# A change to a kernel

A Trainium2 kernel in Tile. Each change is traced through the code before it is run; then its result is given, and at the end why.

## The inputs

From the reference program:

~~~python
D_MODEL = 1024
BATCH = 1
SEQ = 1024
DEPTH = 2
DEC_BATCH = 1
DEC_SEQ = 256
PAST_LEN = 128
GRID_W = 64
HEAD_DIM = 64
N_Q_HEADS = 8
N_KV_HEADS = 2
Q_PER_KV = N_Q_HEADS // N_KV_HEADS
Q_WIDTH = N_Q_HEADS * HEAD_DIM
KV_WIDTH = N_KV_HEADS * HEAD_DIM
SG_GROUPS = 8
SG_GROUP_DIM = 64
SG_WIDTH = SG_GROUPS * SG_GROUP_DIM
CHUNK = 128
Q_BLOCK = 128
D_FF = 2048
CONV_W = 3
ROPE_THETA = 10000.0
EPS = 1e-6
IN_WIDTH = Q_WIDTH + 2 * KV_WIDTH + 2 * SG_WIDTH + 2 * D_MODEL
kernel_name = "hybrid_gqa_gmlp_convffn_encoder"
_drawn_inputs = setup_inputs
def setup_inputs(seed: int = 0) -> dict:
    key = jax.random.key(seed)
    ks = jax.random.split(key, 20)
    f32 = jnp.float32
    def nrm(k, shape, fan_in):
        return jax.random.normal(k, shape, f32) * (fan_in ** -0.5)
    def gain(k, shape):
        return 1.0 + 0.02 * jax.random.normal(k, shape, f32)
    return {
        "x_prompt": jax.random.normal(ks[0], (BATCH, SEQ, D_MODEL), f32),
        "x_sample": jax.random.normal(ks[1], (DEC_BATCH, DEC_SEQ, D_MODEL), f32),
        "attn_norm_g": gain(ks[2], (DEPTH, D_MODEL)),
        "w_in": nrm(ks[3], (DEPTH, D_MODEL, IN_WIDTH), D_MODEL),
        "q_norm_g": gain(ks[4], (DEPTH, HEAD_DIM)),
        "k_norm_g": gain(ks[5], (DEPTH, HEAD_DIM)),
        "sg_norm_g": gain(ks[6], (DEPTH, SG_WIDTH)),
        "sg_w": nrm(ks[7], (DEPTH, SG_GROUPS, CHUNK, CHUNK), CHUNK),
        "sg_b": gain(ks[8], (DEPTH, SG_GROUPS, CHUNK)),
        "w_branch_a": nrm(ks[9], (DEPTH, Q_WIDTH, D_MODEL), Q_WIDTH),
        "w_branch_b": nrm(ks[10], (DEPTH, SG_WIDTH, D_MODEL), SG_WIDTH),
        "w_mix_out": nrm(ks[11], (DEPTH, D_MODEL, D_MODEL), D_MODEL),
        "ffn_norm_g": gain(ks[12], (DEPTH, D_MODEL)),
        "w_up": nrm(ks[13], (DEPTH, D_MODEL, 2 * D_FF), D_MODEL),
        "conv_w": nrm(ks[14], (DEPTH, CONV_W, 2 * D_FF), CONV_W),
        "conv_b": 0.02 * jax.random.normal(ks[15], (DEPTH, 2 * D_FF), f32),
        "w_down": nrm(ks[16], (DEPTH, D_FF, D_MODEL), D_FF),
        "final_norm_g": gain(ks[17], (D_MODEL,)),
    }
def setup_inputs(seed=0):
    import zlib
    import numpy as np
    out = dict(_drawn_inputs(seed))
    spreads = {}
    factors = {'attn_norm_g': 2.934,
     'q_norm_g': 8.0,
     'k_norm_g': 8.0,
     'sg_norm_g': 5.447,
     'sg_b': 5.84,
     'ffn_norm_g': 2.788,
     'conv_b': 2.707,
     'final_norm_g': 2.871}
    for name, (base, spread) in spreads.items():
        noise = np.random.default_rng([zlib.crc32(name.encode()), seed]).standard_normal(out[name].shape)
        drawn = base * np.exp(spread * noise) if base else spread * noise
        out[name] = __import__('jax').numpy.asarray(drawn.astype(out[name].dtype))
    for name, factor in factors.items():
        out[name] = (out[name] * factor).astype(out[name].dtype)
    return out
~~~

## The kernel

This version passes the check below. Parts that the changes do not touch are left out, as marked.

~~~python
import math
from contextlib import ExitStack
import numpy as np
import concourse.bass as bass
import concourse.tile as tile
from concourse import mybir
from concourse._compat import with_exitstack
from concourse.masks import make_identity
F32 = mybir.dt.float32
F32R = mybir.dt.float32r
AF = mybir.ActivationFunctionType
ALU = mybir.AluOpType
AX = mybir.AxisListType
P = 128
D = 1024
S_P, S_S = 1024, 256
NT = S_P + S_S
DEPTH = 2
DFF = 2048
HD = 64
NH = 8
GRID_W = 64
EPS = 1e-6
GO = (0, 512, 1024)
GN = (512, 512, 256)
NTILE = NT // P
TILES_PER_LAYER = 94
CQ, CK, CV, CU, CVS, CGA, CGB = 0, 512, 640, 768, 1280, 1792, 2816
C_ATT, C_FFN, C_FIN, C_SG, C_CW, C_CB = 0, 16, 32, 40, 48, 48 + 192
NCV = 48 + 192 + 64
class FM:
    def __init__(self, alloc, nk, dt, name):
        self.nk, self.dt, self.name, self.alloc = nk, dt, name, alloc
        self.slots = [None, None, None]
    def per(self, g):
        return min(self.nk, 2 if g < 2 else 4)
    def make(self, g):
        if self.slots[g] is None:
            per = self.per(g)
            self.slots[g] = [
                self.alloc([P, per, GN[g]], self.dt, f"{self.name}_{g}_{i}")
                for i in range(self.nk // per)
            ]
        return self
    def slot(self, g, i):
        return self.slots[g][i]
    def ch(self, g, k):
        per = self.per(g)
        return self.slots[g][k // per][:, k % per, :]
    def tok(self, t, k):
# ... lines 51 to 56 stand in the diff
    ctx.enter_context(tc.manual_schedule())
# ... lines 58 to 72 stand in the diff
    nc.vector.memset(ones, 1.0)
    nhalf = cpool.tile([P, 16], F32, name="nhalf")
    nc.vector.memset(nhalf, -0.5)
    cv = cpool.tile([P, NCV], F32, name="cv")
    nc.sync.dma_start(out=cv, in_=cvec)
    class Weights:
        def __init__(self):
            self.nst = 0
            self.nsp = 0
            self.st = {}
            self.hl = {}
        def fetch(self, upto):
            while self.nst < min(upto, DEPTH * TILES_PER_LAYER):
                t = stpool.tile([P, 1024], F32, name=f"st{self.nst}", tag="st")
# ... lines 87 to 89 left out
        def ensure(self, upto):
            while self.nsp < min(upto, DEPTH * TILES_PER_LAYER):
                i = self.nsp
                self.fetch(i + 1)
                st = self.st.pop(i)
                hi = wpool.tile([P, 1024], F32R, name=f"wh{i}", tag="w")
                lo = wpool.tile([P, 1024], F32R, name=f"wl{i}", tag="w")
                nc.scalar.copy(out=hi, in_=st)
                nc.gpsimd.tensor_tensor(out=lo, in0=st, in1=hi.bitcast(F32), op=ALU.subtract)
                self.hl[i] = (hi, lo)
                self.nsp += 1
                self.fetch(i + 4)
        def __getitem__(self, i):
            return self.hl[i]
    W = Weights()
    def wk(i, j, n):
        hi, lo = W[i]
        return hi[:, j * n : (j + 1) * n], lo[:, j * n : (j + 1) * n]
    def mm3(out, whi, wlo, mhi, mlo, start, stop):
        nc.tensor.matmul(out=out, lhsT=whi, rhs=mhi, start=start, stop=False)
        nc.tensor.matmul(out=out, lhsT=whi, rhs=mlo, start=False, stop=False)
        nc.tensor.matmul(out=out, lhsT=wlo, rhs=mhi, start=False, stop=stop)
    def split_hi(out, in_):
        nc.scalar.copy(out=out, in_=in_)
    def split_lo(out, in_, hi, eng):
        eng.tensor_tensor(out=out, in0=in_, in1=hi.bitcast(F32), op=ALU.subtract)
    def rsqrt_small(dst, src, n):
        nc.gpsimd.tensor_tensor(out=dst, in0=src, in1=nhalf[:, :n], op=ALU.pow)
    deferred = []
    def pop_deferred():
        if deferred:
            deferred.pop(0)()
# ... lines 122 to 253 stand in the diff
            xs_dram = xT
# ... lines 255 to 268 stand in the diff
        sgb_t = mpool.tile([P, 4, P], F32, name="sgb_t", tag="m")
        nc.sync.dma_start(out=sgb_t, in_=sgb[l])
        W.ensure(wb0 + 4)
        vsn = []
# ... lines 273 to 288 stand in the diff
            v = smpool.tile([P, 1], F32, name="vv", tag="vv")
            nc.vector.tensor_scalar(
                out=v, in0=ss, scalar1=1.0 / 512, scalar2=EPS, op0=ALU.mult, op1=ALU.add
            )
            r = smpool.tile([P, 1], F32, name="vr", tag="vr")
            rsqrt_small(r, v, 1)
            nc.vector.tensor_scalar_mul(dst, dst, r)
        ushi, uslo = FM(salloc, 4, F32R, "ush"), FM(salloc, 4, F32R, "usl")
# ... lines 297 to 314 stand in the diff
                        rhs=sgw_t[:, c * 256 : (c + 1) * 256], start=True, stop=True,
                    )
# ... lines 317 to 325 left out
            nc.vector.tensor_tensor(out=gu, in0=gu, in1=gate, op=ALU.mult)
            for g in range(3):
                hi = ushi.ch(g, c)
# ... lines 329 to 362 stand in the diff
        rA, rB = [], []
        for i in range(2):
            r = mpool.tile([P, 2, 8, HD], F32, name=f"rope{i}", tag="m")
# ... lines 366 to 368 left out
            if i == 0:
                nc.vector.tensor_scalar_mul(r, r, 1.0 / math.sqrt(HD))
            nc.vector.tensor_tensor(
                out=r, in0=r, in1=gq.unsqueeze(2).to_broadcast([P, 2, 8, HD]), op=ALU.mult
# ... lines 373 to 383 stand in the diff
                out=ss[:, :nh], in_=sq.rearrange("p (h d) -> p h d", d=HD), axis=AX.X, op=ALU.add
            )
            nc.vector.tensor_scalar(
                out=ss[:, :nh], in0=ss[:, :nh], scalar1=1.0 / HD, scalar2=EPS, op0=ALU.mult, op1=ALU.add
# ... lines 388 to 396 left out
            for b in range(2):
                nc.vector.tensor_tensor(
                    out=o4[:, :, :, b], in0=s4[:, :, :, 1 - b],
                    in1=b4[:, :, b].unsqueeze(1).to_broadcast([P, nh, 2, 16]), op=ALU.mult,
# ... lines 401 to 408 stand in the diff
        kvi = wb0 + 28
        kP = [[salloc([P, 1024], F32R, f"kP{h}{j}") for j in range(2)] for h in range(2)]
        kS = salloc([P, 2, 2, 256], F32R, "kS")
        vT = [salloc([P, 4, 2, P], F32R, f"vT{j}") for j in range(3)]
        def kview(h, j, t):
            if t < 8:
# ... lines 415 to 429 stand in the diff
                nc.gpsimd.tensor_tensor(
                    out=kk[:, :, 1, j], in0=kr, in1=kk[:, :, 0, 0].bitcast(F32), op=ALU.subtract
# ... lines 432 to 438 stand in the diff
                        pst[:, (2 * h + j) * P : (2 * h + j + 1) * P],
                        kk[:, h, j].rearrange("p a d -> p (a d)").bitcast(F32), ident,
# ... lines 441 to 447 left out
            else:
                nc.scalar.copy(
# ... lines 450 to 509 stand in the diff
                self.nk = 1024 if t < 8 else 256
                self.p, self.m, self.s = [None, None], [None, None], [None, None]
                self.ps = [None, None]
# ... lines 513 to 519 stand in the diff
                        kk = kP[self.kv][j][:, o : o + w] if self.t < 8 else kS[:, self.kv, j]
                        nc.tensor.matmul(
                            out=ps[:, o : o + w], lhsT=qT[self.t][:, h], rhs=kk,
# ... lines 523 to 529 left out
            def expo(self, a):
                p = salloc([P, 1024], F32, "p")
                s = smpool.tile([P, 1], F32, name="sm", tag="sm")
                nc.scalar.activation(
                    out=p[:, : self.nk], in_=self.ps[a][:, : self.nk], func=AF.Exp, bias=self.m[a],
                    scale=1.0, accum_out=s,
                )
                self.p[a], self.s[a] = p, s
            def scale(self, a):
# ... lines 539 to 544 left out
            def transposes(self, a):
                nb = self.nk // P
                if self.pT is None:
                    self.pT = []
                    for b in range(0, nb, 4):
                        n = min(4, nb)
                        self.pT.append(
                            [salloc([P, n, 256], F32R, "pTh"), salloc([P, n, 256], F32R, "pTl")]
# ... lines 553 to 559 stand in the diff
                        )
                    hi = self.pT[b // 4][0][:, :, a * P : (a + 1) * P]
                    lo = self.pT[b // 4][1][:, :, a * P : (a + 1) * P]
                    nc.scalar.copy(out=hi, in_=ps[:, :n])
                    nc.vector.tensor_tensor(
                        out=lo, in0=ps[:, :n], in1=hi.bitcast(F32), op=ALU.subtract
                    )
            def pv(self):
# ... lines 568 to 574 stand in the diff
                    lhsT = vT[kt // 4][:, kt % 4, self.kv]
                    for j in range(2):
# ... lines 577 to 588 left out
                hi = ohi.tok(self.t, self.hp)
# ... lines 590 to 593 left out
        units = [Unit(t, hp) for t in torder for hp in range(4)]
        for a in range(2):
# ... lines 596 to 601 stand in the diff
                if nx is not None:
                    nx.scores(a)
                u.transposes(a)
                if nx is not None:
                    nx.expo(a)
                    nx.scale(a)
# ... lines 608 to 622 stand in the diff
            b = talloc([P, NT], F32, "tb_s")
# ... lines 624 to 755 stand in the diff
                up_g(j, ps, True)
                round_mid(acts.pop(j // 2 - 1), wi, x)
# ... lines 758 to 777 stand in the diff
    def cols(w, c0, n, ks):
        return w[ks, :, c0 : c0 + n].transpose(1, 0, 2).reshape(P, -1)
# ... lines 780 to 785 left out
    def branch(w, c):
        w4 = w.reshape(4, P, D)
        return np.concatenate([cols(w4, (c + j) * P, P, slice(0, 4)) for j in range(2)], axis=1)
# ... lines 789 to 796 left out
    for i in range(4):
        out.append(cols(w_in, CQ, 512, slice(2 * i, 2 * i + 2)))
    def rnd(w, r):
        wr = w.reshape(-1, P, D)[2 * r : 2 * r + 2]
# ... lines 801 to 810 stand in the diff
        if j >= 2 and j % 2 == 0:
            out.extend(rnd(wd, j // 2 - 1))
        out.append(kblock(wu, (16 + j) * P))
# ... lines 814 to 860 left out
def kernel(**inputs):
# ... lines 862 to 868 left out
    arrays, args = {}, []
    for name in _INS:
        arr = lay[name]
        arrays[f"in_{name}_dram"] = arr
        args.append(
            nc.dram_tensor(f"in_{name}_dram", arr.shape, mybir.dt.from_np(arr.dtype), kind="ExternalInput").ap()
# ... lines 875 to 884 left out
~~~

## The check

Each version is built for the chip and then run in the instruction-level simulator with its race detector on. The run must end, and the outputs must be finite and agree with the reference within bounds. A version can fail by a data race, a semaphore race, a deadlock, NaN or inf, wrong values, a read of memory that it has not written, or a refusal by the build. The simulator fills memory that was never written with NaN and refuses most reads of bytes that still belong to an earlier tile. Tile gives a tile its slot at its first write; tiles of one tag take their slots in the order in which the code first writes them, while other ready work may be reordered; a deadlock over slots is found when the kernel is built. The race detector takes semaphore waits and drains, with what follows from them, as order. Queue order serves between TensorE's matmuls and transposes, except in the row-tile case below; on another engine it does not order a compute instruction's write after an earlier compute instruction's read, whatever the distance. It also counts as data races, when nothing orders them, two engines on one PSUM bank and 32-partition quadrant, reads included; two matmuls from different row tiles of one tiling mode into one bank and quadrant; and two Pool instructions in which different Q7 cores both read or both write the same 16 partitions, the cores being counted from each operand's start partition. A wait on an engine's compute instruction covers its earlier compute instructions. Most reads of SBUF or PSUM bytes last written under another tensor's name are refused, padding included.

## Change 1, to the kernel above

~~~diff
--- before.py
+++ after.py
@@ -51,6 +51,13 @@
         g = min(t // 4, 2)
         o = t * P - GO[g]
         return self.ch(g, k)[:, o : o + P]
+class FMR:
+    def __init__(self, hi, lo):
+        self.h, self.l, self.n = hi, lo, 2 * len(hi)
+    def hi(self, k):
+        return self.h[k // 2][:, k % 2]
+    def lo(self, k):
+        return self.l[k // 2][:, k % 2]
 @with_exitstack
 def encoder_trunk(ctx, tc, xT, wts, sgw, sgb, cvec, qkg, rope, yT):
     nc = tc.nc
@@ -58,15 +65,21 @@
     cpool = ctx.enter_context(tc.tile_pool(name="cpool", bufs=1))
     wpool = ctx.enter_context(tc.tile_pool(name="wpool", bufs=8))
     stpool = ctx.enter_context(tc.tile_pool(name="stpool", bufs=3))
-    spool = ctx.enter_context(tc.tile_pool(name="spool", bufs=36))
+    spool = ctx.enter_context(tc.tile_pool(name="spool", bufs=35))
     tpool = ctx.enter_context(tc.tile_pool(name="tpool", bufs=4))
     mpool = ctx.enter_context(tc.tile_pool(name="mpool", bufs=2))
     smpool = ctx.enter_context(tc.tile_pool(name="smpool", bufs=8))
     dpool = ctx.enter_context(tc.tile_pool(name="dpool", bufs=1, space=bass.MemoryType.DRAM))
+    p2 = ctx.enter_context(tc.tile_pool(name="p2", bufs=2, space=bass.MemoryType.PSUM))
+    p1 = ctx.enter_context(tc.tile_pool(name="p1", bufs=4, space=bass.MemoryType.PSUM))
     def salloc(shape, dt, name):
         return spool.tile(shape, dt, name=name, tag="s")
     def talloc(shape, dt, name):
         return tpool.tile(shape, dt, name=name, tag="t")
+    def two():
+        return p2.tile([P, S_P], F32, name="two", tag="two")
+    def one():
+        return p1.tile([P, 512], F32, name="one", tag="one")
     ident = cpool.tile([P, P], F32, name="ident")
     make_identity(nc, ident)
     ones = cpool.tile([P, P], F32, name="ones")
@@ -122,132 +135,142 @@
     def flush_deferred():
         while deferred:
             deferred.pop(0)()
+    rstd_b = cpool.tile([P, NT], F32, name="rstd_b")
+    rstd_t = cpool.tile([P, 16], F32, name="rstd_t")
     class Norm:
-        def __init__(self, x, g, gcol, hhi, hlo, one, final=False):
-            self.x, self.g, self.gcol = x, g, gcol
-            self.hhi, self.hlo, self.one, self.final = hhi, hlo, one, final
-            self.n = GN[g]
-            self.nt = self.n // P
-            self.acc = None
-            self.tail = None
-        def square(self, i):
-            n = self.n
+        def __init__(self, x, gcol, hhi, hlo):
+            self.x, self.gcol, self.hhi, self.hlo = x, gcol, hhi, hlo
+            self.acc = {}
+        def pair(self, g, i):
+            n = GN[g]
+            if self.hhi is not None:
+                self.hhi.make(g)
+                self.hlo.make(g)
+                for k in (2 * i, 2 * i + 1):
+                    xs, hi = self.x.ch(g, k), self.hhi.ch(g, k)
+                    gk = cv[:, self.gcol + k : self.gcol + k + 1]
+                    nc.scalar.activation(out=hi, in_=xs, func=AF.Identity, scale=gk)
+                    nc.vector.scalar_tensor_tensor(
+                        out=self.hlo.ch(g, k), in0=xs, scalar=gk, in1=hi.bitcast(F32),
+                        op0=ALU.mult, op1=ALU.subtract,
+                    )
             sq = talloc([P, 2, n], F32, f"sq{i}")
-            if self.g < 2:
-                src = self.x.slot(self.g, i)
+            if g < 2:
+                src = self.x.slot(g, i)
             else:
                 src = self.x.slot(2, i // 2)[:, 2 * (i % 2) : 2 * (i % 2) + 2, :]
             nc.scalar.activation(out=sq, in_=src, func=AF.Square)
             if i == 0:
-                self.acc = sq
-            elif i < 3:
-                nc.gpsimd.tensor_tensor(out=self.acc, in0=self.acc, in1=sq, op=ALU.add)
+                self.acc[g] = sq
             else:
-                self.tail = sq
-        def stat(self):
-            ps = self.one.tile([P, 512], F32, name="ps_stat", tag="one")
-            for t in range(self.nt):
-                o = t * P
-                parts = [self.acc[:, 0], self.acc[:, 1], self.tail[:, 0], self.tail[:, 1]]
-                for j, a in enumerate(parts):
-                    nc.tensor.matmul(
-                        out=ps[:, t : t + 1], lhsT=a[:, o : o + P], rhs=ones[:, 0:1],
-                        start=(j == 0), stop=(j == 3),
-                    )
+                acc = self.acc[g]
+                nc.gpsimd.tensor_tensor(out=acc, in0=acc, in1=sq, op=ALU.add)
+                if i == 3:
+                    nc.gpsimd.tensor_tensor(out=acc[:, 0], in0=acc[:, 0], in1=acc[:, 1], op=ALU.add)
+        def stat(self, g):
+            nt = GN[g] // P
+            acc = self.acc.pop(g)
+            ps = one()
+            for t in range(nt):
+                nc.tensor.matmul(
+                    out=ps[:, t : t + 1], lhsT=acc[:, 0, t * P : (t + 1) * P], rhs=ones[:, 0:1],
+                    start=True, stop=True,
+                )
             v = smpool.tile([P, 4], F32, name="nv", tag="nv")
-            r = smpool.tile([P, 4], F32, name="nr", tag="nr")
-            nt = self.nt
             nc.vector.tensor_scalar(
                 out=v[:, :nt], in0=ps[:, :nt], scalar1=1.0 / D, scalar2=EPS,
                 op0=ALU.mult, op1=ALU.add,
             )
-            rsqrt_small(r[:, :nt], v[:, :nt], nt)
+            r = rstd_t[:, 4 * g : 4 * g + nt]
+            rsqrt_small(r, v[:, :nt], nt)
             self.diag = talloc([P, 4, P], F32, "diag")
             nc.vector.tensor_tensor(
                 out=self.diag[:, :nt], in0=ident.unsqueeze(1).to_broadcast([P, nt, P]),
-                in1=r[:, :nt].unsqueeze(2).to_broadcast([P, nt, P]), op=ALU.mult,
-            )
-        def apply(self):
-            n = self.n
-            pb = self.one.tile([P, 512], F32, name="ps_b", tag="one")
+                in1=r.unsqueeze(2).to_broadcast([P, nt, P]), op=ALU.mult,
+            )
+        def bcast(self, g):
+            n = GN[g]
+            ps = one()[:, :n]
             nc.tensor.matmul(
-                out=pb[:, :n], lhsT=ones, rhs=self.diag[:, : self.nt].rearrange("p a b -> p (a b)"),
+                out=ps, lhsT=ones, rhs=self.diag[:, : n // P].rearrange("p a b -> p (a b)"),
                 start=True, stop=True,
             )
-            per = 2 if self.g < 2 else 4
-            self.hhi.make(self.g)
-            if not self.final:
-                self.hlo.make(self.g)
+            nc.scalar.copy(out=rstd_b[:, GO[g] : GO[g] + n], in_=ps)
+        def finish(self, g, y):
+            per = self.x.per(g)
+            n = GN[g]
             for i in range(8 // per):
-                xs = self.x.slot(self.g, i)
-                ht = self.hhi.slot(self.g, i) if self.final else talloc([P, per, n], F32, "ht")
+                xs = self.x.slot(g, i)
                 for j in range(per):
                     k = i * per + j
                     nc.vector.scalar_tensor_tensor(
-                        out=ht[:, j], in0=xs[:, j], scalar=cv[:, self.gcol + k : self.gcol + k + 1],
-                        in1=pb[:, :n], op0=ALU.mult, op1=ALU.mult,
+                        out=xs[:, j], in0=xs[:, j], scalar=cv[:, self.gcol + k : self.gcol + k + 1],
+                        in1=rstd_b[:, GO[g] : GO[g] + n], op0=ALU.mult, op1=ALU.mult,
                     )
-                if self.final:
-                    o = i * per * P
-                    nc.sync.dma_start(
-                        out=yT[o : o + per * P, GO[self.g] : GO[self.g] + n].rearrange(
-                            "(c p) n -> p c n", p=P
-                        ),
-                        in_=ht,
-                    )
-                else:
-                    hi = self.hhi.slot(self.g, i)
-                    split_hi(hi, ht)
-                    split_lo(self.hlo.slot(self.g, i), ht, hi, nc.vector if i % 2 else nc.gpsimd)
-    def psum(name):
-        st = ExitStack()
-        big = st.enter_context(tc.tile_pool(name=name + "big", bufs=2, space=bass.MemoryType.PSUM))
-        one = st.enter_context(tc.tile_pool(name=name + "one", bufs=2, space=bass.MemoryType.PSUM))
-        return st, big, one
-    def bigtile(pool):
-        return pool.tile([P, 1536], F32, name="big", tag="big")
-    def onetile(pool):
-        return pool.tile([P, 512], F32, name="one", tag="one")
-    def feature_chunk(ps, wb, ahi, alo, nk, groups=(0, 1, 2)):
-        for g in groups:
-            out = ps[:, GO[g] : GO[g] + GN[g]]
-            for k in range(nk):
-                whi, wlo = wb(k)
-                mm3(out, whi, wlo, ahi.ch(g, k), alo.ch(g, k), k == 0, k == nk - 1)
-    def load_x(src, x):
+                o = i * per * P
+                nc.sync.dma_start(
+                    out=y[o : o + per * P, GO[g] : GO[g] + n].rearrange("(c p) n -> p c n", p=P),
+                    in_=xs,
+                )
+    def feature_group(ps, g, wb, ahi, alo, nk):
+        out = ps[0][:, GO[g] : GO[g] + GN[g]] if g < 2 else ps[1][:, : GN[2]]
+        for k in range(nk):
+            whi, wlo = wb(k)
+            mm3(out, whi, wlo, ahi.ch(g, k), alo.ch(g, k), k == 0, k == nk - 1)
+    def feature_chunk(wb, ahi, alo, nk):
+        ps = (two(), one())
         for g in range(3):
-            x.make(g)
-            per = 2 if g < 2 else 4
-            for i in range(8 // per):
-                nc.sync.dma_start(
-                    out=x.slot(g, i),
-                    in_=src[i * per * P : (i + 1) * per * P, GO[g] : GO[g] + GN[g]].rearrange(
-                        "(c p) n -> p c n", p=P
-                    ),
-                )
+            feature_group(ps, g, wb, ahi, alo, nk)
+        return ps
+    def times(out, ps, in1):
+        return [
+            lambda: nc.vector.tensor_tensor(out=out[:, :S_P], in0=ps[0], in1=in1[:, :S_P], op=ALU.mult),
+            lambda: nc.vector.tensor_tensor(
+                out=out[:, S_P:], in0=ps[1][:, :S_S], in1=in1[:, S_P:], op=ALU.mult
+            ),
+        ]
+    def run(fs):
+        for f in fs:
+            f()
+    def token_rows(ps, t, wi, per, n):
+        for k in range(8):
+            whi, wlo = wk(wi + k // per, k % per, n)
+            nc.tensor.matmul(out=ps, lhsT=hhi.tok(t, k), rhs=whi, start=(k == 0), stop=False)
+            nc.tensor.matmul(out=ps, lhsT=hhi.tok(t, k), rhs=wlo, start=False, stop=False)
+            nc.tensor.matmul(out=ps, lhsT=hlo.tok(t, k), rhs=whi, start=False, stop=(k == 7))
+            yield k
+    def move_x(src, dst, xx, g, load):
+        per = xx.per(g)
+        for i in range(8 // per):
+            d = (src if load else dst)[i * per * P : (i + 1) * per * P, GO[g] : GO[g] + GN[g]].rearrange(
+                "(c p) n -> p c n", p=P
+            )
+            if load:
+                nc.sync.dma_start(out=xx.slot(g, i), in_=d)
+            else:
+                nc.sync.dma_start(out=d, in_=xx.slot(g, i))
     x = FM(salloc, 8, F32, "x0")
-    st, big, one = psum("p0")
+    hhi, hlo = FM(salloc, 8, F32R, "hh0"), FM(salloc, 8, F32R, "hl0")
+    norm = Norm(x, C_ATT, hhi, hlo)
     for g in range(3):
         x.make(g)
-        per = 2 if g < 2 else 4
-        for i in range(8 // per):
-            nc.sync.dma_start(
-                out=x.slot(g, i),
-                in_=xT[i * per * P : (i + 1) * per * P, GO[g] : GO[g] + GN[g]].rearrange(
-                    "(c p) n -> p c n", p=P
-                ),
-            )
+        move_x(xT, None, x, g, True)
         if g == 0:
             W.fetch(3)
-    hhi, hlo = FM(salloc, 8, F32R, "hh0"), FM(salloc, 8, F32R, "hl0")
-    for g in range(3):
-        nm = Norm(x, g, C_ATT, hhi, hlo, one)
-        for i in range(4):
-            nm.square(i)
-        nm.stat()
-        nm.apply()
-        if g == 0:
-            W.ensure(4)
+    for i in range(4):
+        norm.pair(0, i)
+        W.ensure(i + 1)
+    todo = {}
+    for i in range(4):
+        todo[(0, i)] = [lambda i=i: norm.pair(1, i)]
+    todo[(0, 0)].append(lambda: norm.stat(0))
+    todo[(1, 0)] = [lambda: norm.bcast(0)]
+    for i in range(4):
+        todo[(2, i)] = [lambda i=i: norm.pair(2, i)]
+    todo[(1, 3)] = [lambda: norm.stat(1)]
+    todo[(2, 0)].append(lambda: norm.bcast(1))
+    todo[(4, 0)] = [lambda: norm.stat(2)]
+    todo[(5, 0)] = [lambda: norm.bcast(2)]
     for l in range(DEPTH):
         wb0 = l * TILES_PER_LAYER
         if l == 0:
@@ -255,14 +278,7 @@
         else:
             xs_dram = dpool.tile([D, NT], F32, name="xspill")
             for g in range(3):
-                per = 2 if g < 2 else 4
-                for i in range(8 // per):
-                    nc.sync.dma_start(
-                        out=xs_dram[i * per * P : (i + 1) * per * P, GO[g] : GO[g] + GN[g]].rearrange(
-                            "(c p) n -> p c n", p=P
-                        ),
-                        in_=x.slot(g, i),
-                    )
+                move_x(None, xs_dram, x, g, False)
         x = None
         sgw_t = mpool.tile([P, 1024], F32, name="sgw_t", tag="m")
         nc.sync.dma_start(out=sgw_t, in_=sgw[l])
@@ -273,16 +289,16 @@
         for t in range(NTILE):
             if t % 2 == 0:
                 vsn.append(salloc([P, 2, 512], F32, f"vsn{t}"))
-            ps = onetile(one)
-            for k in range(8):
-                whi, wlo = wk(wb0 + k // 2, k % 2, 512)
-                nc.tensor.matmul(out=ps, lhsT=hhi.tok(t, k), rhs=whi, start=(k == 0), stop=False)
-                nc.tensor.matmul(out=ps, lhsT=hhi.tok(t, k), rhs=wlo, start=False, stop=False)
-                nc.tensor.matmul(out=ps, lhsT=hlo.tok(t, k), rhs=whi, start=False, stop=(k == 7))
-                if t == NTILE - 1 and k % 2 == 1:
-                    W.ensure(wb0 + 4 + k // 2 + 1)
+            ps = one()
+            for k in token_rows(ps, t, wb0, 2, 512):
+                if k % 2 == 1:
+                    run(todo.pop((t, k // 2), []))
+                    if t == NTILE - 1:
+                        W.ensure(wb0 + 4 + k // 2 + 1)
             dst = vsn[t // 2][:, t % 2]
-            nc.scalar.activation(out=dst, in_=ps, func=AF.Gelu_apprx_tanh)
+            nc.scalar.activation(
+                out=dst, in_=ps, func=AF.Gelu_apprx_tanh, scale=rstd_t[:, t : t + 1]
+            )
             sq = talloc([P, 512], F32, "vsq")
             ss = smpool.tile([P, 1], F32, name="vss", tag="vss")
             nc.scalar.activation(out=sq, in_=dst, func=AF.Square, accum_out=ss)
@@ -297,18 +313,11 @@
         for g in range(3):
             ushi.make(g)
             uslo.make(g)
-        for c in range(4):
-            wi = wb0 + 4 + c
-            ps = bigtile(big)
-            feature_chunk(ps, lambda k: wk(wi, k, P), hhi, hlo, 8)
-            W.ensure(wi + 4)
-            gu = talloc([P, NT], F32, "gu")
-            nc.scalar.activation(out=gu, in_=ps[:, :NT], func=AF.Gelu_apprx_tanh)
+        def spatial(c, gu):
             gate = talloc([P, NT], F32, "gate")
             for tp in range(NTILE // 2):
-                pso = onetile(one)
+                pso = one()
                 for j in range(2):
-                    t = 2 * tp + j
                     nc.tensor.matmul(
                         out=pso[:, j * 256 : (j + 1) * 256],
                         lhsT=vsn[tp][:, j, c * P : (c + 1) * P],
@@ -329,34 +338,40 @@
                 src = gu[:, GO[g] : GO[g] + GN[g]]
                 split_hi(hi, src)
                 split_lo(uslo.ch(g, c), src, hi, nc.gpsimd)
+        for c in range(4):
+            wi = wb0 + 4 + c
+            ps = feature_chunk(lambda k: wk(wi, k, P), hhi, hlo, 8)
+            W.ensure(wi + 4)
+            gu = talloc([P, NT], F32, "gu")
+            run(times(gu, ps, rstd_b))
+            nc.scalar.activation(out=gu, in_=gu, func=AF.Gelu_apprx_tanh)
+            spatial(c, gu)
         tb_d, ga_d = [], []
         base = wb0 + 8
         for c in range(8):
             gbi = base + 3 * (c // 2) + (0 if c % 2 == 0 else 2)
             wbi = base + 3 * (c // 2) + 1
-            ps = bigtile(big)
-            feature_chunk(ps, lambda k: wk(gbi, k, P), hhi, hlo, 8)
+            ps = feature_chunk(lambda k: wk(gbi, k, P), hhi, hlo, 8)
             if c % 2 == 0:
                 W.ensure(gbi + 4)
             sg = talloc([P, NT], F32, "sgb")
-            nc.scalar.activation(out=sg, in_=ps[:, :NT], func=AF.Sigmoid)
-            ps2 = bigtile(big)
-            feature_chunk(ps2, lambda k: wk(wbi, (c % 2) * 4 + k, P), ushi, uslo, 4)
+            run(times(sg, ps, rstd_b))
+            nc.scalar.activation(out=sg, in_=sg, func=AF.Sigmoid)
+            ps = feature_chunk(lambda k: wk(wbi, (c % 2) * 4 + k, P), ushi, uslo, 4)
             if c % 2 == 1:
                 W.ensure(gbi + 4)
-            tb = talloc([P, NT], F32, "tb")
-            nc.vector.tensor_tensor(out=tb, in0=sg, in1=ps2[:, :NT], op=ALU.mult)
+            run(times(sg, ps, sg))
             d = dpool.tile([P, NT], F32, name=f"tbd{l}_{c}")
-            nc.sync.dma_start(out=d, in_=tb)
+            nc.sync.dma_start(out=d, in_=sg)
             tb_d.append(d)
         ushi = uslo = None
         base = wb0 + 20
         for c in range(8):
-            ps = bigtile(big)
-            feature_chunk(ps, lambda k: wk(base + c, k, P), hhi, hlo, 8)
+            ps = feature_chunk(lambda k: wk(base + c, k, P), hhi, hlo, 8)
             W.ensure(base + c + 4)
             sg = talloc([P, NT], F32, "sga")
-            nc.scalar.activation(out=sg, in_=ps[:, :NT], func=AF.Sigmoid)
+            run(times(sg, ps, rstd_b))
+            nc.scalar.activation(out=sg, in_=sg, func=AF.Sigmoid)
             d = dpool.tile([P, NT], F32, name=f"gad{l}_{c}")
             nc.sync.dma_start(out=d, in_=sg)
             ga_d.append(d)
@@ -373,11 +388,13 @@
             )
             rA.append(r[:, 0])
             rB.append(r[:, 1])
-        def norm_rope(src, nh, i, pos):
+        def norm_rope(src, nh, i, t):
             n = nh * HD
+            pos = t if t < 8 else t - 8
+            rx = rstd_t[:, t : t + 1]
             tmp = talloc([P, 1280], F32, "rt")
             sq, t1 = tmp[:, 0:n], tmp[:, 512 : 512 + n]
-            nc.scalar.activation(out=sq, in_=src, func=AF.Square)
+            nc.scalar.activation(out=sq, in_=src, func=AF.Square, scale=rx)
             ss = smpool.tile([P, 8], F32, name="qss", tag="qss")
             r = smpool.tile([P, 8], F32, name="qr", tag="qr")
             nc.vector.tensor_reduce(
@@ -401,8 +418,9 @@
                 )
             nc.gpsimd.tensor_tensor(out=t1, in0=t1, in1=sq, op=ALU.add)
             t3 = t1.rearrange("p (h d) -> p h d", d=HD)
-            nc.vector.tensor_tensor(
-                out=t3, in0=t3, in1=r[:, :nh].unsqueeze(2).to_broadcast([P, nh, HD]), op=ALU.mult
+            nc.vector.scalar_tensor_tensor(
+                out=t3, in0=t3, scalar=rx, in1=r[:, :nh].unsqueeze(2).to_broadcast([P, nh, HD]),
+                op0=ALU.mult, op1=ALU.mult,
             )
             return t3
         torder = (8, 9, 0, 1, 2, 3, 4, 5, 6, 7)
@@ -415,15 +433,16 @@
                 return kP[h][j][:, t * P : (t + 1) * P]
             return kS[:, h, j, (t - 8) * P : (t - 7) * P]
         def kv_post(t, ps):
-            pos = t if t < 8 else t - 8
+            rx = rstd_t[:, t : t + 1]
             v3 = ps[:, 128:256].rearrange("p (h d) -> p h d", d=HD)
             dst = vT[t // 4][:, t % 4]
-            nc.scalar.copy(out=dst[:, :, 0:HD], in_=v3)
-            nc.vector.tensor_tensor(
-                out=dst[:, :, HD:P], in0=v3, in1=dst[:, :, 0:HD].bitcast(F32), op=ALU.subtract
-            )
-            kr = norm_rope(ps[:, 0:128], 2, 1, pos)
-            kk = talloc([P, 2, 2, 2, HD], F32R, "kk")
+            kr = norm_rope(ps[:, 0:128], 2, 1, t)
+            nc.scalar.activation(out=dst[:, :, 0:HD], in_=v3, func=AF.Identity, scale=rx)
+            nc.vector.scalar_tensor_tensor(
+                out=dst[:, :, HD:P], in0=v3, scalar=rx, in1=dst[:, :, 0:HD].bitcast(F32),
+                op0=ALU.mult, op1=ALU.subtract,
+            )
+            kk = salloc([P, 2, 2, 2, HD], F32R, "kk")
             for j in range(2):
                 nc.scalar.copy(out=kk[:, :, 0, j], in_=kr)
             for j in range(2):
@@ -432,7 +451,7 @@
                 )
             return kk
         def kv_tr(t, kk):
-            pst = onetile(one)
+            pst = one()
             for h in range(2):
                 for j in range(2):
                     nc.tensor.transpose(
@@ -450,60 +469,45 @@
                     out=kS[:, :, :, (t - 8) * P : (t - 7) * P],
                     in_=pst.rearrange("p (h j n) -> p h j n", h=2, j=2),
                 )
-        W.ensure(kvi + 2)
-        pend = None
-        for t in torder:
-            ps = bigtile(big)[:, 0:256]
-            for k in range(8):
-                whi, wlo = wk(kvi + k // 4, k % 4, 256)
-                nc.tensor.matmul(out=ps, lhsT=hhi.tok(t, k), rhs=whi, start=(k == 0), stop=False)
-                nc.tensor.matmul(out=ps, lhsT=hhi.tok(t, k), rhs=wlo, start=False, stop=False)
-                nc.tensor.matmul(out=ps, lhsT=hlo.tok(t, k), rhs=whi, start=False, stop=(k == 7))
-                if t == torder[-1] and k == 3:
-                    W.ensure(kvi + 5)
-            if pend is not None:
-                kv_tr(*pend)
-            pend = (t, kv_post(t, ps))
-        W.ensure(kvi + 6)
         qi = kvi + 2
         qT = {}
         def q_post(t, ps):
-            qr = norm_rope(ps, NH, 0, t if t < 8 else t - 8)
+            qr = norm_rope(ps, NH, 0, t)
             qq = salloc([P, NH, 2, HD], F32R, "qq")
             split_hi(qq[:, :, 0], qr)
             split_lo(qq[:, :, 1], qr, qq[:, :, 0], nc.vector)
             return qq
         def q_tr(t, qq):
             qT[t] = salloc([P, NH, P], F32R, f"qT{t}")
-            pst = bigtile(big)
+            pst = two()
             for h in range(NH):
                 nc.tensor.transpose(
                     pst[:, h * P : (h + 1) * P], qq[:, h].rearrange("p a d -> p (a d)").bitcast(F32), ident
                 )
-            nc.scalar.copy(out=qT[t].rearrange("p h n -> p (h n)"), in_=pst[:, 0:1024])
-        kvpend, pend = pend, None
+            nc.scalar.copy(out=qT[t].rearrange("p h n -> p (h n)"), in_=pst)
+        W.ensure(kvi + 2)
+        pend = []
         for t in torder:
-            ps = onetile(one)
-            for k in range(8):
-                whi, wlo = wk(qi + k // 2, k % 2, 512)
-                nc.tensor.matmul(out=ps, lhsT=hhi.tok(t, k), rhs=whi, start=(k == 0), stop=False)
-                nc.tensor.matmul(out=ps, lhsT=hhi.tok(t, k), rhs=wlo, start=False, stop=False)
-                nc.tensor.matmul(out=ps, lhsT=hlo.tok(t, k), rhs=whi, start=False, stop=(k == 7))
-            if kvpend is not None:
-                kv_tr(*kvpend)
-                kvpend = None
-            if pend is not None:
-                q_tr(*pend)
-            pend = (t, q_post(t, ps))
-        W.ensure(qi + 4 + 4)
-        q_tr(*pend)
+            ps = one()
+            for k in token_rows(ps[:, :256], t, kvi, 4, 256):
+                if t == torder[-1] and k == 3:
+                    W.ensure(kvi + 5)
+            if len(pend) == 3:
+                f, *a = pend.pop(0)
+                f(*a)
+            pend.append((kv_tr, t, kv_post(t, ps)))
+        W.ensure(kvi + 6)
+        for t in torder:
+            ps = one()
+            for k in token_rows(ps, t, qi, 2, 512):
+                if t == torder[-1] and k % 2 == 1:
+                    W.ensure(qi + 4 + k // 2 + 1)
+            while len(pend) >= 2:
+                f, *a = pend.pop(0)
+                f(*a)
+            pend.append((q_tr, t, q_post(t, ps)))
         hhi = hlo = None
-        st.close()
         ohi, olo = FM(salloc, 4, F32R, "oh"), FM(salloc, 4, F32R, "ol")
-        st = ExitStack()
-        psS = st.enter_context(tc.tile_pool(name=f"psS{l}", bufs=2, space=bass.MemoryType.PSUM))
-        psT = st.enter_context(tc.tile_pool(name=f"psT{l}", bufs=2, space=bass.MemoryType.PSUM))
-        psO = st.enter_context(tc.tile_pool(name=f"psO{l}", bufs=2, space=bass.MemoryType.PSUM))
         class Unit:
             def __init__(self, t, hp):
                 self.t, self.hp, self.kv = t, hp, hp // 2
@@ -513,7 +517,7 @@
                 self.pT = None
             def scores(self, a):
                 h = 2 * self.hp + a
-                ps = psS.tile([P, 1024], F32, name="ps_s", tag="s")
+                ps = two()
                 w = min(512, self.nk)
                 for o in range(0, self.nk, w):
                     for j in range(2):
@@ -553,7 +557,7 @@
                         )
                 for b in range(0, nb, 4):
                     n = min(4, nb)
-                    ps = psT.tile([P, 4, P], F32, name="ps_t", tag="t")
+                    ps = one().rearrange("p (a n) -> p a n", n=P)
                     for j in range(n):
                         nc.tensor.transpose(
                             ps[:, j], self.p[a][:, (b + j) * P : (b + j + 1) * P], ident
@@ -568,7 +572,7 @@
                 g = min(self.t // 4, 2)
                 ohi.make(g)
                 olo.make(g)
-                ps = psO.tile([P, 256], F32, name="ps_o", tag="o")
+                ps = one()[:, :256]
                 nb = self.nk // P
                 for b in range(nb):
                     kt = b if self.t < 8 else 8 + b
@@ -596,6 +600,9 @@
             units[0].scores(a)
             units[0].expo(a)
             units[0].scale(a)
+            if pend:
+                f, *args = pend.pop(0)
+                f(*args)
         for i, u in enumerate(units):
             nx = units[i + 1] if i + 1 < len(units) else None
             for a in range(2):
@@ -608,15 +615,7 @@
             if i > 0:
                 units[i - 1].pv()
                 units[i - 1] = None
-        units[-1].pv()
-        units = None
-        kP = kS = vT = qT = None
-        st.close()
-        st, big, one = psum(f"p1{l}")
         x = FM(salloc, 8, F32, f"xm{l}")
-        load_x(xs_dram, x)
-        hhi, hlo = FM(salloc, 8, F32R, "hhf"), FM(salloc, 8, F32R, "hlf")
-        wi = wb0 + 34
         gates = {}
         def load_gates(c):
             a = talloc([P, NT], F32, "ga_s")
@@ -624,132 +623,152 @@
             nc.sync.dma_start(out=a, in_=ga_d[c])
             nc.sync.dma_start(out=b, in_=tb_d[c])
             gates[c] = (a, b)
-        ms = {}
-        def merge(c, tile_i):
-            if c % 2 == 0:
-                ms[c // 2] = [
-                    [salloc([P, 2, 512], F32R, "mh0"), salloc([P, 2, 512], F32R, "ml0")],
-                    [salloc([P, 2, 512], F32R, "mh1"), salloc([P, 2, 512], F32R, "ml1")],
-                ]
-                m2 = salloc([P, 2, 2, 256], F32R, "m2")
-                ms[c // 2].append([m2[:, 0], m2[:, 1]])
-            ps = bigtile(big)
-            feature_chunk(ps, lambda k: wk(tile_i, (c % 2) * 4 + k, P), ohi, olo, 4)
+        def operand(n, name):
+            out = []
+            for g in range(2):
+                out.append(FMR([salloc([P, 2, 512], F32R, f"{name}h{g}") for _ in range(n // 2)],
+                               [salloc([P, 2, 512], F32R, f"{name}l{g}") for _ in range(n // 2)]))
+            s2 = [salloc([P, 2, 2, 256], F32R, f"{name}2") for _ in range(n // 2)]
+            out.append(FMR([a[:, 0] for a in s2], [a[:, 1] for a in s2]))
+            return out
+        def put(op, k, buf):
+            for g in range(3):
+                src = buf[:, GO[g] : GO[g] + GN[g]]
+                split_hi(op[g].hi(k), src)
+                split_lo(op[g].lo(k), src, op[g].hi(k), nc.gpsimd)
+        def merge(c, tile_i, op, k, later, mid=None):
+            ps = (two(), one())
+            for g in (2, 0, 1):
+                if g == 1 and mid is not None:
+                    mid()
+                feature_group(ps, g, lambda k: wk(tile_i, (c % 2) * 4 + k, P), ohi, olo, 4)
             a, b = gates.pop(c)
-            nc.vector.tensor_tensor(out=a, in0=a, in1=ps[:, :NT], op=ALU.mult)
-            nc.vector.tensor_tensor(out=a, in0=a, in1=b, op=ALU.add)
-            if c + 2 < 8:
-                load_gates(c + 2)
-            for g in range(3):
-                src = a[:, GO[g] : GO[g] + GN[g]]
-                hi = ms[c // 2][g][0][:, c % 2]
-                split_hi(hi, src)
-                split_lo(ms[c // 2][g][1][:, c % 2], src, hi, nc.gpsimd)
-        def accumulate(acts, g, oc, tile_i, xx):
-            ps = onetile(one)[:, : GN[g]]
-            for k in range(2):
-                whi, wlo = wk(tile_i + oc // 4, (oc % 4) * 2 + k, P)
-                mm3(ps, whi, wlo, acts[g][0][:, k], acts[g][1][:, k], k == 0, k == 1)
+            def fin():
+                put(op, k, a)
+                if c + 2 < 8:
+                    load_gates(c + 2)
+            fs = times(a, ps, a) + [
+                lambda: nc.gpsimd.tensor_tensor(out=a, in0=a, in1=b, op=ALU.add),
+                fin,
+            ]
+            if later:
+                deferred.extend(fs)
+            else:
+                run(fs)
+        def accumulate(op, g, oc, wblock, xx):
+            ps = one()[:, : GN[g]]
+            n = op[g].n
+            for k in range(n):
+                whi, wlo = wblock(oc, k)
+                mm3(ps, whi, wlo, op[g].hi(k), op[g].lo(k), k == 0, k == n - 1)
             dst = xx.ch(g, oc)
             nc.vector.tensor_tensor(out=dst, in0=dst, in1=ps, op=ALU.add)
             pop_deferred()
-        def round_mid(acts, tile_i, xx):
+        def round_mid(op, tile_i, xx):
+            wblock = lambda oc, k: wk(tile_i + oc // 4, (oc % 4) * 2 + k, P)
             for oc in range(8):
                 for g in range(3):
-                    accumulate(acts, g, oc, tile_i, xx)
+                    accumulate(op, g, oc, wblock, xx)
                 if oc % 4 == 3:
                     W.ensure(tile_i + oc // 4 + 4)
             flush_deferred()
-        def round_last(acts, tile_i, xx, mknorm):
-            norms = [mknorm(g) for g in range(3)]
+        def round_last(op, tile_i, xx, nm):
+            n = op[0].n
+            per = 8 // n
+            wblock = lambda oc, k: wk(tile_i + oc // per, (oc % per) * n + k, P)
+            W.ensure(tile_i + n)
             for g in range(3):
                 for oc in range(8):
-                    accumulate(acts, g, oc, tile_i, xx)
-                    if g > 0 and oc == 1:
-                        norms[g - 1].stat()
+                    accumulate(op, g, oc, wblock, xx)
+                    if oc % 2 == 1:
+                        nm.pair(g, oc // 2)
                     if g > 0 and oc == 3:
-                        norms[g - 1].apply()
-                    if oc % 2 == 1:
-                        norms[g].square(oc // 2)
-            W.ensure(tile_i + 2 + 4)
-            norms[2].stat()
-            norms[2].apply()
+                        nm.stat(g - 1)
+                    if g > 0 and oc == 6:
+                        nm.bcast(g - 1)
+                    if g == 2 and oc % per == per - 1:
+                        W.ensure(tile_i + 4 + oc // per + 1)
         load_gates(0)
+        for g in range(3):
+            x.make(g)
+            move_x(xs_dram, None, x, g, True)
+        wi = wb0 + 34
+        m0 = operand(2, "m0")
+        merge(0, wi, m0, 0, False, mid=units[-1].pv)
         load_gates(1)
-        merge(0, wi)
-        merge(1, wi)
+        units = None
+        merge(1, wi, m0, 1, False)
         W.ensure(wi + 4)
-        wi += 1
-        for r in range(4):
-            if r < 3:
-                merge(2 * r + 2, wi)
-                round_mid(ms.pop(r), wi + 1, x)
-                merge(2 * r + 3, wi)
-                W.ensure(wi + 3 + 4)
-                wi += 3
-            else:
-                round_last(ms.pop(r), wi, x, lambda g: Norm(x, g, C_FFN + 8 * l, hhi, hlo, one))
-                wi += 2
-        ohi = olo = None
-        def conv(ps, dst, j):
+        m1 = operand(2, "m1")
+        merge(2, wi + 1, m1, 0, False)
+        merge(3, wi + 1, m1, 1, True)
+        W.ensure(wi + 5)
+        round_mid(m0, wi + 2, x)
+        m0 = None
+        m2 = operand(4, "m2")
+        for c in range(4, 8):
+            merge(c, wi + 4 + (c - 4) // 2, m2, c - 4, c == 7)
+            if c % 2 == 1:
+                W.ensure(wi + 8 + (c - 4) // 2)
+        round_mid(m1, wi + 6, x)
+        kP = kS = vT = qT = m1 = None
+        hhi, hlo = FM(salloc, 8, F32R, "hhf"), FM(salloc, 8, F32R, "hlf")
+        norm = Norm(x, C_FFN + 8 * l, hhi, hlo)
+        round_last(m2, wi + 8, x, norm)
+        wi += 12
+        m2 = ohi = olo = None
+        def conv(ps, j):
+            raw = talloc([P, NT], F32, "raw")
+            dst = talloc([P, NT], F32, "conv")
             c0 = C_CW + l * 96 + j
             w0, w1, w2 = (cv[:, c0 + 32 * i : c0 + 32 * i + 1] for i in range(3))
             bias = cv[:, C_CB + l * 32 + j : C_CB + l * 32 + j + 1]
-            nc.scalar.activation(out=dst, in_=ps[:, :NT], func=AF.Identity, scale=w1, bias=bias)
             def tap(o, n, w, shift):
                 d = dst[:, o : o + n]
                 nc.vector.scalar_tensor_tensor(
-                    out=d, in0=ps[:, o + shift : o + shift + n], scalar=w, in1=d,
+                    out=d, in0=raw[:, o + shift : o + shift + n], scalar=w, in1=d,
                     op0=ALU.mult, op1=ALU.add,
                 )
-            return [
-                lambda: tap(1, S_P - 1, w0, -1),
-                lambda: tap(0, S_P - 1, w2, 1),
+            return dst, times(raw, ps, rstd_b) + [
+                lambda: nc.scalar.activation(out=dst, in_=raw, func=AF.Identity, scale=w1, bias=bias),
+                lambda: tap(1, 511, w0, -1),
+                lambda: tap(512, 512, w0, -1),
+                lambda: tap(0, 512, w2, 1),
+                lambda: tap(512, 511, w2, 1),
                 lambda: tap(S_P + 1, S_S - 1, w0, -1),
                 lambda: tap(S_P, S_S - 1, w2, 1),
             ]
         acts = {}
         gbuf = {}
-        def up_g(j, ps, defer):
-            buf = talloc([P, NT], F32, "cg")
+        def up_g(j, ps, later):
+            buf, fs = conv(ps, j)
             gbuf[j] = buf
-            todo = conv(ps, buf, j)
-            todo.append(lambda: nc.scalar.activation(out=buf, in_=buf, func=AF.Gelu_apprx_tanh))
-            if defer:
-                deferred.extend(todo)
+            fs.append(lambda: nc.scalar.activation(out=buf, in_=buf, func=AF.Gelu_apprx_tanh))
+            if later:
+                deferred.extend(fs)
             else:
-                for f in todo:
-                    f()
+                run(fs)
         def up_v(j, ps):
             if j % 2 == 0:
-                a2 = None
-                acts[j // 2] = [
-                    [salloc([P, 2, 512], F32R, "ah0"), salloc([P, 2, 512], F32R, "al0")],
-                    [salloc([P, 2, 512], F32R, "ah1"), salloc([P, 2, 512], F32R, "al1")],
-                ]
-                a2 = salloc([P, 2, 2, 256], F32R, "a2")
-                acts[j // 2].append([a2[:, 0], a2[:, 1]])
-            buf = talloc([P, NT], F32, "cvv")
-            for f in conv(ps, buf, 16 + j):
-                f()
-            gb_ = gbuf.pop(j)
-            nc.vector.tensor_tensor(out=buf, in0=buf, in1=gb_, op=ALU.mult)
-            for g in range(3):
-                src = buf[:, GO[g] : GO[g] + GN[g]]
-                hi = acts[j // 2][g][0][:, j % 2]
-                split_hi(hi, src)
-                split_lo(acts[j // 2][g][1][:, j % 2], src, hi, nc.gpsimd)
-        psg, psv = bigtile(big), bigtile(big)
+                acts[j // 2] = operand(2, "act")
+            buf, fs = conv(ps, 16 + j)
+            run(fs)
+            nc.vector.tensor_tensor(out=buf, in0=buf, in1=gbuf.pop(j), op=ALU.mult)
+            put(acts[j // 2], j % 2, buf)
+        psg, psv = (two(), one()), (two(), one())
         for g in range(3):
-            feature_chunk(psg, lambda k: wk(wi, k, P), hhi, hlo, 8, groups=(g,))
-            feature_chunk(psv, lambda k: wk(wi + 1, k, P), hhi, hlo, 8, groups=(g,))
+            feature_group(psg, g, lambda k: wk(wi, k, P), hhi, hlo, 8)
+            if g == 0:
+                norm.stat(2)
+            feature_group(psv, g, lambda k: wk(wi + 1, k, P), hhi, hlo, 8)
+            if g == 0:
+                norm.bcast(2)
         up_g(0, psg, False)
         up_v(0, psv)
         W.ensure(wi + 2 + 3)
         wi += 2
         for j in range(1, 16):
-            ps = bigtile(big)
-            feature_chunk(ps, lambda k: wk(wi, k, P), hhi, hlo, 8)
+            ps = feature_chunk(lambda k: wk(wi, k, P), hhi, hlo, 8)
             W.ensure(wi + 4)
             wi += 1
             if j % 2 == 0:
@@ -758,20 +777,26 @@
                 wi += 2
             else:
                 up_g(j, ps, False)
-            ps = bigtile(big)
-            feature_chunk(ps, lambda k: wk(wi, k, P), hhi, hlo, 8)
+            ps = feature_chunk(lambda k: wk(wi, k, P), hhi, hlo, 8)
             W.ensure(wi + 4)
             wi += 1
             up_v(j, ps)
-        last = l == DEPTH - 1
-        if last:
-            yo = FM(salloc, 8, F32, "yo")
-            mk = lambda g: Norm(x, g, C_FIN, yo, None, one, final=True)
+        if l < DEPTH - 1:
+            hhi, hlo = FM(salloc, 8, F32R, "hhn"), FM(salloc, 8, F32R, "hln")
+            norm = Norm(x, C_ATT + 8 * (l + 1), hhi, hlo)
         else:
-            hhi, hlo = FM(salloc, 8, F32R, "hhn"), FM(salloc, 8, F32R, "hln")
-            mk = lambda g: Norm(x, g, C_ATT + 8 * (l + 1), hhi, hlo, one)
-        round_last(acts.pop(7), wi, x, mk)
-    st.close()
+            hhi = hlo = None
+            norm = Norm(x, C_FIN, None, None)
+        round_last(acts.pop(7), wi, x, norm)
+        todo = {
+            (0, 0): [lambda: norm.stat(2)],
+            (1, 0): [lambda: norm.bcast(2)],
+        }
+    norm.finish(0, yT)
+    norm.finish(1, yT)
+    norm.stat(2)
+    norm.bcast(2)
+    norm.finish(2, yT)
 def _pack_weights(w_in, wa, wb, wm, wu, wd):
     w_in = w_in.reshape(8, P, -1)
     out = []
@@ -801,10 +826,13 @@
         a = wr.reshape(2, P, 8, P).transpose(1, 2, 0, 3)
         return [a[:, :4].reshape(P, 1024), a[:, 4:].reshape(P, 1024)]
     out.append(branch(wa, 0))
-    for r in range(4):
-        if r < 3:
-            out.append(branch(wa, 2 * r + 2))
-        out.extend(rnd(wm, r))
+    out.append(branch(wa, 2))
+    out.extend(rnd(wm, 0))
+    out.append(branch(wa, 4))
+    out.append(branch(wa, 6))
+    out.extend(rnd(wm, 1))
+    last = wm.reshape(8, P, 8, P)[4:].transpose(1, 2, 0, 3)
+    out.extend(last[:, 2 * i : 2 * i + 2].reshape(P, 1024) for i in range(4))
     wu = wu.reshape(8, P, -1)
     for j in range(16):
         out.append(kblock(wu, j * P))
~~~

### Trace

1. The hunks, in the diff's order.
- FMR: indexes lists of [P,2,n] pairs.
- Pools: spool 36 to 35 slots; persistent PSUM p2 (2 x [P,1024]) and p1 (4 x [P,512]).
- Norm: adds rstd_b [P,1280] and rstd_t [P,16]; operands become x·g, with rstd applied after the matmuls. tpool carries acc, sq and diag.
- feature_group, times, token_rows, move_x: helpers. `todo` spreads norm work over the token loop.
- Spatial, branch and gate loops multiply by rstd_b.
- norm_rope and kv_post use rstd_t; kk moves to spool; kv/q transposes wait in `pend`.
- Attention uses `two()` and `one()`; the last pv moves into merge(0).
- Merge/round: operands m0, m1 (2 chunks) and m2 (4); weights repacked.
- conv stages `raw` in SBUF; the tail uses finish().

2. PSUM. p2 takes 2 x 4 KiB and p1 4 x 2 KiB: 16 KiB, all eight banks. No other PSUM pool remains printed. The FFN opening holds two `two` and two `one` tiles plus stat and bcast, so four ones at most. It fits exactly.

3. SBUF bytes. Growth: rstd_b 5120, rstd_t 64, one spool slot −4096, tag "nr" −256 at 32 B padding: +832. Printed total: cpool about 7488, wpool 32768, stpool 12288, spool 143360, tpool 20480, mpool 8192, smpool about 2300 to 2600, near 227100. The old total, about 226300, already exceeds 212992 and passes, so the limit lies above that; the Trainium skill gives 229376 active bytes per partition. The gq tile (lines 366-368) is unseen. The new sum is below 229376 by about 2 KiB; a two-buffer gq of 512 B would still fit.

4. What frees a spool slot: the Python name or the last accessor? In the old q loop, hhi/hlo (20), kP/kS/vT (8) and ten qT already total 38 by name, above 36. Release therefore follows accessors, and `norm.x` holding a reference costs nothing.

5. Spool, layer start. x takes 10, hhi/hlo 20, vsn 5: exactly 35, even if no x slot has returned. ushi/uslo take 5+5 after x's last reads (pair(2,3), or the spill in layer 1): 20+5+10 = 35. Every release needed lies earlier in the code.

6. Spool, kv and q. The kv end: 20+8+three kk = 31. q at t=8: `while len(pend) >= 2` pops kv_tr(5) and kv_tr(6), leaving kk7 and qq8: 30. After t=9 the four g2 operand slots go; t=2 holds 16+8+3 qT+2 qq = 29. The loop leaves q_tr(6) and q_tr(7), popped after units[0]'s two softmaxes. units[0] has t=8, needing only qT[8] and kS. kS was filled by kv_tr(8) and kv_tr(9) in the kv loop.

7. Spool, attention and merge. At t=0: kP/vT 6, qT 8, oh/ol 6, p 2, pT 8: 30. At the tail x is loaded beside pT 4, vT 2, oh/ol 10: 26; m0 gives 31. Then x 10, oh/ol 10, m0 5, m1 5 = 30. After round_mid(m0): 25, and m2's ten make 35. In round_last(m2), g=0 holds 10+10+8 = 28; m2's g0 quarter then leaves, 10+6+16 = 32; last 10+2+20 = 32. FFN: 30+5 = 35; its last round 10+5+20 = 35. No count passes 35.

8. tpool. At (0,0): acc0, acc1, diag0. In round_last g=1, oc=3: acc0, acc1, sq, diag, four. Merge: gates 0 first; fin loads gates 2, then load_gates(1) reuses gates 0, whose last read is put's. Later there are two gate pairs at most. FFN: gbuf, raw, conv: three. This holds too.

9. wpool holds four hi/lo pairs, so where tiles are finished in the order of their first writes, as in the stretches below, tile i needs tile i−4 finished. Last q token, k=1: `W.ensure(qi + 4 + k // 2 + 1)` creates qi+4 after qi's last read. `W.ensure(wi + 5)` creates wi+4 after merges 0 and 1. round_mid(m0, wi+2): wi+5 after wi+1, wi+6 after wi+2. c=5 creates wi+7 after wi+3; c=7 creates wi+8 after wi+4. round_mid(m1): wi+9, wi+10 after wi+5, wi+6. round_last ensures wi+11 after wi+7, then from g=2, oc=1, wi+12 after wi+8. The final FFN round ends at tile_i+5, the next layer's fourth tile. No cycle.

10. Weight layout. The packing list: 1+1+2+1+1+2+4 = 12, as before (1+9+2). `last` reshapes to [P, oc, k, P]; two oc per tile give column (oc%2)*4+k, which wblock reads with per=2, n=4. m2's chunks 0-3 are branch chunks 4-7, matching `[4:]`.

11. Is rstd written before use? stat(0) runs inside t=0 before its GELU reads column 0; stat(1) at t=1 precedes t=4; stat(2) at t=4 precedes t=8. bcast(2) at t=5 precedes the first gu multiply. Layer 1: columns 0-7 come from round_last, stat(2) at (0,0). FFN: bcast(2) precedes up_g(0). hhi for t=4 is written by pair(1,·) in t=0, and for t=8 in t=2. diag is consumed before the next stat.

12. Values. q squares with scale rx, and the rotated raw q is multiplied by rx and r; V gets rx before its split. Conv taps: 1..511, 512..1023 with shift −1; 0..511, 512..1022 with +1; sample range unchanged. All within [0,1280). Deferred merges finish through pop_deferred, at the latest in flush_deferred, before their operand is multiplied.

13. Legality. New Vector operations take at most one PSUM input each; GpSimd gets only SBUF (acc, a, b, rstd_t).

14. The riskiest place is spool at exactly 35 with m2 beside x, oh/ol and m1; `round_mid(m0, wi + 2, x)` before `operand(4, "m2")` closes it. The unseen gq size leaves a small doubt over space. The forecast is that the version passes.

Verdict before the run: it passes the check (chance of passing: 83 in 100).

### Result

The version passed the check.

## Why change 1 passed

A near version deadlocked:

~~~text
DeadlockException: Deadlock detected!
Tile ot_7029 (needed by I-7030, InstTensorCopy from kernel.py::586) is waiting for a slot of tag 't' of pool 'tpool' (bufs=4); all of that tag's slots are held by ga_s_6932, ga_s_7008, tb_s_6933, tb_s_7009.
If the tiles on a line above must be live at the same time, raise bufs= for their tag or give some of them another tag.
  line 902, in kernel: with _tile.TileContext(nc) as tc:
~~~

From that version to this one:

~~~diff
--- before.py
+++ after.py
@@ -637,6 +637,10 @@
                 split_hi(op[g].hi(k), src)
                 split_lo(op[g].lo(k), src, op[g].hi(k), nc.gpsimd)
-        def merge(c, tile_i, op, k, later):
-            ps = feature_chunk(lambda k: wk(tile_i, (c % 2) * 4 + k, P), ohi, olo, 4)
+        def merge(c, tile_i, op, k, later, mid=None):
+            ps = (two(), one())
+            for g in (2, 0, 1):
+                if g == 1 and mid is not None:
+                    mid()
+                feature_group(ps, g, lambda k: wk(tile_i, (c % 2) * 4 + k, P), ohi, olo, 4)
             a, b = gates.pop(c)
             def fin():
@@ -686,5 +690,4 @@
                         W.ensure(tile_i + 4 + oc // per + 1)
         load_gates(0)
-        load_gates(1)
         for g in range(3):
             x.make(g)
@@ -692,6 +695,6 @@
         wi = wb0 + 34
         m0 = operand(2, "m0")
-        merge(0, wi, m0, 0, False)
-        units[-1].pv()
+        merge(0, wi, m0, 0, False, mid=units[-1].pv)
+        load_gates(1)
         units = None
         merge(1, wi, m0, 1, False)
~~~

The place that could break most easily is the last unit's `pv`, now run inside the merge phase. Its tile `ot`, whose allocation is not printed, comes from `tpool`, with four slots of tag 't'. A gate pair takes two.

In the near version both pairs were loaded first. `merge(0)` ran whole, its `fin` calling `load_gates(c + 2)`, and only then `units[-1].pv()`. The message shows two `ga_s` and two `tb_s` tiles holding all four slots while `ot_7029` waits. By the gap in their ids, these are likely gates 1 and gates 2. They are released by `merge(1)` and `merge(2)`, whose matmuls read the `ohi`/`olo` that this `pv` must still write: a cycle. The rule comes from the check and the message: slots of a tag go in the order of first writes, and `ot` follows both pairs.

Here `mid=units[-1].pv` runs before group 1, with only gates 0 loaded, so `ot` has a free slot. `load_gates(1)` follows `merge(0)`, when gates 0 is finished. The same placement writes chunk 3 for t=7 before `merge(0)` reads it in group 1. The near order put that read first; that fault was not run, since the build stopped. The kernel before the change ran `units[-1].pv()` before any gate was loaded.

On a chip. No chip run of this version is shown, and a pass in the simulator leaves that open.

The trace in hindsight. The forecast was right. Step 13 decided part of it: group order 2, 0, then `pv`, then 1 puts the `oh` write before its read. Step 8 recounts gate slots correctly ("two gate pairs at most") but leaves out `ot`, the tile whose slot the near version lacked, so the pressure at `pv` was never weighed; `ot`'s allocation lies in left-out lines. Step 14 placed the risk in `spool` instead. The counts of 35 in `spool`, +832 bytes and 12 weight tiles recompute. The pass settles the space doubt over the unseen gq size in step 3, for this build.

To carry over. When a change moves a producer's last step in among its consumers, count the slots of each shared tag at that point, prefetched tiles included, and check that no holder's release depends on the step still waiting for a slot.
